# A change to a kernel

A Trainium2 kernel in Tile for eight cores. Each change is traced through the code before it is run; then its result is given, and at the end why.

## The inputs

From the reference program:

~~~python
D_MODEL = 1024
BATCH = 1
SEQ = 2048
DEPTH = 2
N_MIXERS = 2
N_GDN_LAYERS = (DEPTH + N_MIXERS - 1) // N_MIXERS
N_GLA_LAYERS = DEPTH // N_MIXERS
CHUNK = 64
CONV_K = 4
GDN_HEADS = 8
GDN_DK = 128
GDN_DV = 256
GDN_KEY = GDN_HEADS * GDN_DK
GDN_VAL = GDN_HEADS * GDN_DV
GDN_QKV = 2 * GDN_KEY + GDN_VAL
GDN_IN = GDN_QKV + GDN_VAL + 2 * GDN_HEADS
GLA_HEADS = 4
GLA_DK = 128
GLA_DV = 256
GLA_KEY = GLA_HEADS * GLA_DK
GLA_VAL = GLA_HEADS * GLA_DV
GLA_RANK = 16
GLA_GATE_NORM = 16.0
GLA_IN = 2 * GLA_KEY + 2 * GLA_VAL + GLA_RANK
DEEP_ALPHA = (2.0 * DEPTH) ** 0.25
DEEP_BETA = (8.0 * DEPTH) ** -0.25
LN_EPS = 1e-5
RMS_EPS = 1e-6
L2_EPS = 1e-6
kernel_name = "hybrid_gdn_gla_deepnorm"
_drawn_inputs = setup_float32
def setup_float32(seed: int = 0) -> dict:
    key = jax.random.key(0)
    ks = jax.random.split(key, 16)
    f32 = jnp.float32
    def nrm(k, shape, s):
        return jax.random.normal(k, shape, f32) * s
    NA, NB, D = N_GDN_LAYERS, N_GLA_LAYERS, D_MODEL
    x = nrm(ks[0], (BATCH, SEQ, D), 1.0)
    gdn_col = jnp.concatenate([jnp.ones((2 * GDN_KEY,), f32), jnp.full((GDN_VAL,), DEEP_BETA, f32),
                               jnp.ones((GDN_VAL + 2 * GDN_HEADS,), f32)])
    gdn_w_in = nrm(ks[1], (NA, D, GDN_IN), D ** -0.5) * gdn_col
    gdn_conv_w = nrm(ks[2], (NA, CONV_K, GDN_QKV), CONV_K ** -0.5)
    gdn_a_log = jnp.log(jax.random.uniform(ks[3], (NA, GDN_HEADS), f32, 1.0, 16.0))
    dt = jnp.exp(jax.random.uniform(ks[4], (NA, GDN_HEADS), f32, math.log(1e-3), math.log(1e-1)))
    gdn_dt_bias = dt + jnp.log(-jnp.expm1(-dt))
    gdn_norm_w = 1.0 + nrm(ks[5], (NA, GDN_DV), 0.02)
    gdn_w_out = nrm(ks[6], (NA, GDN_VAL, D), (GDN_VAL ** -0.5) * DEEP_BETA)
    gla_col = jnp.concatenate([jnp.ones((2 * GLA_KEY,), f32), jnp.full((GLA_VAL,), DEEP_BETA, f32),
                               jnp.ones((GLA_VAL + GLA_RANK,), f32)])
    gla_w_in = nrm(ks[7], (NB, D, GLA_IN), D ** -0.5) * gla_col
    gla_w_gk_up = nrm(ks[8], (NB, GLA_RANK, GLA_KEY), GLA_RANK ** -0.5)
    gla_b_gk = nrm(ks[9], (NB, GLA_KEY), 0.1)
    gla_norm_w = 1.0 + nrm(ks[10], (NB, GLA_DV), 0.02)
    gla_w_out = nrm(ks[11], (NB, GLA_VAL, D), (GLA_VAL ** -0.5) * DEEP_BETA)
    ln_g = 1.0 + nrm(ks[12], (DEPTH, D), 0.02)
    ln_b = nrm(ks[13], (DEPTH, D), 0.02)
    return {"x": x, "gdn_w_in": gdn_w_in, "gdn_conv_w": gdn_conv_w, "gdn_a_log": gdn_a_log,
            "gdn_dt_bias": gdn_dt_bias, "gdn_norm_w": gdn_norm_w, "gdn_w_out": gdn_w_out,
            "gla_w_in": gla_w_in, "gla_w_gk_up": gla_w_gk_up, "gla_b_gk": gla_b_gk,
            "gla_norm_w": gla_norm_w, "gla_w_out": gla_w_out, "ln_g": ln_g, "ln_b": ln_b}
def setup_float32(seed=0):
    import zlib
    import numpy as np
    out = dict(_drawn_inputs(seed))
    spreads = {}
    factors = {'gdn_norm_w': 8.0, 'gla_b_gk': 6.168, 'gla_norm_w': 8.0}
    for name, (base, spread) in spreads.items():
        noise = np.random.default_rng([zlib.crc32(name.encode()), seed]).standard_normal(out[name].shape)
        drawn = base * np.exp(spread * noise) if base else spread * noise
        out[name] = __import__('jax').numpy.asarray(drawn.astype(out[name].dtype))
    for name, factor in factors.items():
        out[name] = (out[name] * factor).astype(out[name].dtype)
    return out
def setup_inputs():
    return {k: jnp.asarray(v).astype(jnp.bfloat16) for k, v in setup_float32(0).items()}
~~~

## The kernel

This version passes the check below. Parts that the changes do not touch are left out, as marked.

~~~python
import numpy as np
import ml_dtypes
import concourse.bass as bass
import concourse.tile as tile
from concourse import mybir
from concourse.kernels.custom_comms.mesh import (
    tile_mesh_allgather_device,
    tile_mesh_alltoall_device,
)
from concourse.libnrt import PhysicalAddress, get_dma_mask_from_physical, logical_to_physical_core_id
BF = mybir.dt.bfloat16
F32 = mybir.dt.float32
F16 = mybir.dt.float16
U8 = mybir.dt.uint8
U16 = mybir.dt.uint16
AF = mybir.ActivationFunctionType
OP = mybir.AluOpType
ALPHA = 4.0 ** 0.25
GROUPS = [list(range(8))]
def input_shard_spec():
    return {}
def _consts():
# ... lines 23 to 48 left out
def kernel(tc, ins, outs):
    nc = tc.nc
    pid = nc.partition_id()
    ident, upper, lowst, masks, rm = _consts()
    bf = ml_dtypes.bfloat16
    consts = {
        "ident": nc.inline_tensor(ident.astype(bf), name="c_ident"),
        "cum": nc.inline_tensor(
            np.stack([upper, lowst, np.ones((128, 128), np.float32)], 1).astype(np.float16), name="c_cum"),
        "mask": nc.inline_tensor(masks, name="c_mask"),
        "rm": nc.inline_tensor(rm.astype(np.float16), name="c_rm"),
    }
    with (
        tc.sbuf_pool(name="wpool", bufs=1) as wp,
        tc.sbuf_pool(name="big", bufs=1) as big,
        tc.psum_pool(name="psA", bufs=3) as psA,
        tc.psum_pool(name="psR", bufs=2) as psR,
        tc.psum_pool(name="psS", bufs=1) as psS,
    ):
        run(tc, nc, ins, outs[0], pid, consts, wp, big, psA, psR, psS)
def gather_to_rank0(tc, dst, src):
    def route(logical, node):
        first = logical - logical % 8
        home = logical_to_physical_core_id(first, node, trn_type="TRN2")
        mine = logical_to_physical_core_id(logical, node, trn_type="TRN2")
        return PhysicalAddress.from_phys(home), get_dma_mask_from_physical(mine, home)
    with tc.collective(replica_groups=GROUPS, shared_outs=[dst[:]], sems=2) as cc:
        recv, passed = cc.sems
        inc = cc.remote_sem_update_broadcast(passed).ins.remote_sem_inc()
        for arm in tc.SwitchCoreId([mybir.EngineType.Pool], n=256):
            first = arm.logical - arm.logical % 8
            pa, mask = route(arm.logical, arm.node_id_4)
            total = sum(bin(route(first + i, arm.node_id_4)[1]).count("1") for i in range(8))
            cc.remote_dma(dst[:, arm.logical % 8, :], src[:], remote_sem=recv, pid=pa.pnc, routing_id=pa.rid,
                          dma_engine_mask=mask)
            if arm.logical == first:
                cc.wait_inc(recv, total, acquire=[dst[:]])
        cc.wait_inc(passed, inc, acquire=[dst[:]])
def bcast(ap, n):
    return ap.unsqueeze(1).to_broadcast([ap.shape[0], n, ap.shape[1]])
def merge(*lists):
    for l in lists:
        for u in l:
            u()
def run(tc, nc, ins, out, pid, consts, wp, big, psA, psR, psS):
    x = ins["x"]
    idb = wp.tile([128, 128], BF, name="idb")
    cum = wp.tile([128, 3, 128], F16, name="cum")
    msk = wp.tile([128, 15, 128], U16, name="msk")
    cols = wp.tile([128, 18], F32, name="cols")
    xTh = [big.tile([128, 8, 1024], BF, name=f"xT{t}", offset=16384 * t) for t in range(2)]
    w0 = big.tile([128, 8, 768], BF, name="w0", offset=32768)
    og = [None, None]
    l1 = Layer1(tc, nc, ins, out, pid, consts, wp, big, psA, psR, psS, idb, msk)
    def xs(k, a, b):
        return xTh[a // 1024][:, k, a % 1024:(b - 1) % 1024 + 1]
    win = ins["gdn_w_in"]
    conv = ins["gdn_conv_w"]
    with (
        tc.sbuf_pool(name="l0", bufs=1) as p0,
        tc.sbuf_pool(name="l0b", bufs=2) as p2,
        tc.sbuf_pool(name="l0c", bufs=3) as p3,
        tc.sbuf_pool(name="l0d", bufs=4) as p4,
        tc.sbuf_pool(name="l0e", bufs=8) as p8,
    ):
        wab = p0.tile([128, 8, 16], BF, name="wab")
        rows = p0.tile([18, 128], BF, name="rows")
        ab = p0.tile([128, 2, 8], BF, name="ab")
        EM = p0.tile([128, 16, 128], BF, name="EM")
        EB = p0.tile([128, 16, 128], BF, name="EB")
        dg = p0.tile([128, 16, 128], BF, name="dg")
        def xload(b):
            nc.sync.dma_start_transpose(out=xTh[b // 4][:, :, (b % 4) * 256:(b % 4 + 1) * 256], in_=x[0, b * 256:(b + 1) * 256, :])
        def wl(q, dst, src, n):
            q.dma_start(out=w0[:, :, dst:dst + n],
                        in_=win[0, :, bass.ds(src + pid * n, n)].rearrange("(k p) f -> p k f", p=128))
# ... lines 125 to 145 left out
        ones = p0.tile([128, 1], BF, name="ones")
        nc.vector.memset(ones[:], 1.0)
        S32 = p0.tile([128, 256], F32, name="S32")
        nc.vector.memset(S32[:], 0.0)
        half = p0.tile([128, 8], F32, name="half")
        nhalf = p0.tile([128, 8], F32, name="nhalf")
        nc.vector.memset(half[:], 0.5)
        nc.vector.memset(nhalf[:], -0.5)
        warm = p0.tile([128, 1], F32, name="warm")
        nc.gpsimd.tensor_tensor(out=warm[:], in0=half[:, 0:1], in1=half[:, 0:1], op=OP.pow)
        Ybuf = [p0.tile([128, 2, 128], BF, name=f"Y{j}") for j in range(3)]
# ... lines 157 to 159 left out
        def taps():
            ps = psA.tile([128, 18], F32, name="A")
            nc.tensor.matmul(ps[:], lhsT=rows[:], rhs=idb[0:18, 0:18], start=True, stop=True)
            nc.vector.tensor_copy(out=cols[:], in_=ps[:])
            for i in range(16):
                nc.vector.tensor_scalar(out=dg[:, i, :], in0=idb[:], scalar1=cols[:, i:i + 1], scalar2=None, op0=OP.mult)
        pv_ = nc.vector.partition_id()
        abf = p0.tile([128, 2, 8], F32, name="abf")
        ab1 = p0.tile([128, 2, 1], F32, name="ab1")
        ea = p0.tile([128, 1], F32, name="ea")
# ... lines 170 to 172 left out
        beta = p0.tile([128, 16], F32, name="beta")
        neg = p0.tile([128, 16], F32, name="neg")
        eg = p0.tile([128, 3, 16], F32, name="eg")
        gg = p0.tile([128, 16], F32, name="gg")
        g16 = p0.tile([128, 16], F16, name="g16")
        def gates(c0, c1):
            m = c1 - c0
            sl = slice(c0, c1)
            return [lambda: gates_a(c0, m, sl), lambda: gates_b(m, sl)] + [
                lambda b=b: gates_c(b) for b in range(c0, c1, 4)]
        def gates_a(c0, m, sl):
            lg = psA.tile([128, m, 16], F32, name="A")
# ... lines 185 to 188 left out
            lga = p0.tile([128, 12, 16], F32, name="lga")
            nc.vector.tensor_copy(out=lga[:, 0:m, :], in_=lg[:])
            bl = p2.tile([128, 12], F32, name="bl")
            zl = p2.tile([128, 12], F32, name="zl")
            az = p2.tile([128, 12], F32, name="az")
# ... lines 194 to 206 left out
        def gates_b(m, sl):
            gps = psA.tile([128, 3, m], F32, name="A")
            for j in range(3):
                nc.tensor.matmul(gps[:, j, :], lhsT=cum[:, j, :], rhs=g16[:, sl], start=True, stop=True)
            nc.scalar.activation(out=eg[:, :, sl], in_=gps[:], func=AF.Exp)
            nc.vector.tensor_scalar(out=neg[:, sl], in0=eg[:, 0, sl], scalar1=-1.0, scalar2=None, op0=OP.mult)
        def gates_c(b):
            gm = p2.tile([128, 4, 128], F16, name="gm")
# ... lines 215 to 217 left out
            pe = psA.tile([128, 4, 128], F32, name="A")
# ... lines 219 to 224 left out
            pb = psA.tile([128, 4, 128], F32, name="A")
# ... lines 226 to 230 left out
        def stage_p(b):
# ... lines 232 to 234 left out
            def start():
                d["pT"] = p2.tile([128, 4, 259], BF, name="pT")
                if b == 0:
                    nc.gpsimd.memset(d["pT"][:, :, 0:3], 0.0)
                else:
                    nc.gpsimd.tensor_copy(out=d["pT"][:, :, 0:3], in_=st[b - 1]["pT"][:, :, 256:259])
            def proj(f):
                def go():
                    if f == 2:
                        start()
                    pp = psA.tile([128, 2, 256], F32, name="A")
                    for i in range(2):
                        for k in range(8):
                            nc.tensor.matmul(pp[:, i, :], lhsT=w0[:, k, (f + i) * 128:(f + i + 1) * 128],
                                             rhs=xs(k, t0, t0 + 256), start=(k == 0), stop=(k == 7))
                    nc.scalar.activation(out=d["pT"][:, f:f + 2, 3:259], in_=pp[:], func=AF.Copy)
                return go
            def conv_kq():
                kq = d["kq"] = p2.tile([128, 2, 2, 128], BF, name="kq")
                pc = psA.tile([128, 2, 2, 128], F32, name="A")
                for f in range(2):
                    for j in range(4):
                        nc.tensor.matmul(pc[:, f, :, :], lhsT=dg[:, 4 * f + j, :], rhs=d["pT"][:, f, j:j + 256],
                                         start=(j == 0), stop=(j == 3))
                for f in range(2):
                    nc.scalar.activation(out=kq[:, :, 1 - f, :], in_=pc[:, f, :, :], func=AF.Silu)
            def conv_v():
                pc = psA.tile([128, 2, 256], F32, name="A")
                for i in range(2):
                    for h in range(2):
                        for j in range(4):
                            nc.tensor.matmul(pc[:, i, h * 128:(h + 1) * 128],
                                             lhsT=d["pT"][:, 2 + h, i * 128 + j:i * 128 + j + 128],
                                             rhs=dg[:, 8 + 4 * h + j, :], start=(j == 0), stop=(j == 3))
                d["vt"] = p2.tile([128, 2, 256], BF, name="vt")
                nc.scalar.activation(out=d["vt"][:], in_=pc[:], func=AF.Silu)
            def norms():
                kq = d["kq"]
                sq = p0.tile([128, 2, 2, 128], BF, name="sq")
                nc.vector.tensor_tensor(out=sq[:], in0=kq[:], in1=kq[:], op=OP.mult)
                pn = psA.tile([128, 2, 2], F32, name="A")
# ... lines 276 to 278 left out
                ss = d["ss"] = p8.tile([128, 2, 2], F32, name="ss")
                nc.vector.tensor_scalar(out=ss[:], in0=pn[:], scalar1=1e-6, scalar2=None, op0=OP.add)
                irk = p2.tile([128, 2], F32, name="irk")
                nc.gpsimd.tensor_tensor(out=irk[:], in0=ss[:, 0, :], in1=half[:, 0:2], op=OP.pow)
                cc = d["cc"] = p3.tile([128, 2], F32, name="cc")
                nc.vector.reciprocal(out=cc[:], in_=ss[:, 0, :])
                nc.vector.tensor_tensor(out=cc[:], in0=cc[:], in1=beta[:, n0:n0 + 2], op=OP.mult)
                ncc = d["ncc"] = p3.tile([128, 2], F32, name="ncc")
                nc.vector.tensor_scalar(out=ncc[:], in0=cc[:], scalar1=-1.0, scalar2=None, op0=OP.mult)
                vp = d["vp"] = p3.tile([128, 2, 256], BF, name="vp")
                for i in range(2):
                    nc.gpsimd.tensor_scalar(out=vp[:, i, :], in0=d["vt"][:, i, :], scalar1=irk[:, i:i + 1], scalar2=None, op0=OP.mult)
            def scores():
                kq = d["kq"]
                pq = psA.tile([128, 2, 2, 128], F32, name="A")
                for i in range(2):
                    nc.tensor.matmul(pq[:, i, :, :], lhsT=kq[:, i, 0, :], rhs=kq[:, i, :, :], start=True, stop=True)
                NT = d["NT"] = p2.tile([128, 2, 128], BF, name="NT")
                for i in range(2):
                    nc.vector.scalar_tensor_tensor(out=NT[:, i, :], in0=pq[:, i, 0, :], scalar=d["ncc"][:, i:i + 1],
                                                   in1=EM[:, n0 + i, :], op0=OP.mult, op1=OP.mult)
                qk = d["qk"] = p3.tile([128, 2, 128], BF, name="qk")
                nc.vector.tensor_tensor(out=qk[:], in0=pq[:, :, 1, :], in1=EM[:, n0:n0 + 2, :], op=OP.mult)
            def ktok():
                kq = d["kq"]
                pk = psA.tile([128, 2, 128], F32, name="A")
                for i in range(2):
                    nc.tensor.matmul(pk[:, i, :], lhsT=kq[:, i, 0, :], rhs=idb[:], start=True, stop=True)
                kw = d["kw"] = p3.tile([128, 2, 128], BF, name="kw")
                kd = d["kd"] = p3.tile([128, 2, 128], BF, name="kd")
# ... lines 309 to 312 left out
                qd = d["qd"] = p3.tile([128, 2, 128], BF, name="qd")
                nc.gpsimd.tensor_tensor(out=qd[:], in0=kq[:, :, 1, :], in1=EB[:, n0:n0 + 2, :], op=OP.mult)
            return [proj(2), proj(0), conv_v, conv_kq, norms, scores, ktok]
        def stage_r(b):
            d = st[b]
            units = []
            def first():
                X = d["X"] = p2.tile([128, 2, 128], BF, name="X")
                XT = d["XT"] = p3.tile([128, 2, 128], BF, name="XT")
                nc.gpsimd.tensor_copy(out=X[:], in_=bcast(idb[:], 2))
                nc.gpsimd.tensor_copy(out=XT[:], in_=bcast(idb[:], 2))
                pr = psR.tile([128, 2, 128], F32, name="R")
                for i in range(2):
                    nc.tensor.matmul(pr[:, i, :], lhsT=d["NT"][:, i, :], rhs=idb[:], start=True, stop=True)
                nc.vector.copy_predicated(XT[:], bcast(msk[:, 7, :], 2), d["NT"][:])
                nc.vector.copy_predicated(X[:], bcast(msk[:, 0, :], 2), pr[:])
            def half_of(ap, s, side):
                return ap.rearrange("p c f -> p (c f)").rearrange("p (n two s) -> p n two s", two=2, s=s)[:, :, side, :]
            def level(l):
                s = 1 << l
                nb = 64 >> l
                def ystep():
                    X, NT = d["X"], d["NT"]
                    py = psR.tile([128, 2, nb, s], F32, name="R")
                    for i in range(2):
                        nc.tensor.matmul(py[:, i, :, :], lhsT=NT[:, i, :], rhs=half_of(X[:, i:i + 1, :], s, 0),
                                         start=True, stop=True)
                    Y = d["Y"] = Ybuf[yi[0] % 3]
                    yi[0] += 1
                    nc.scalar.activation(out=half_of(Y[:], s, 0), in_=py[:].rearrange("p c n s -> p (c n) s"), func=AF.Copy)
                def xstep():
                    X, XT, Y = d["X"], d["XT"], d["Y"]
                    pt = psR.tile([128, 2, 2, nb, s], F32, name="R")
                    if l < 6:
                        for i in range(2):
                            nc.tensor.matmul(pt[:, 0, i, :, :], lhsT=XT[:, i, :], rhs=half_of(Y[:, i:i + 1, :], s, 0),
                                             start=True, stop=True)
                    for i in range(2):
                        nc.tensor.matmul(pt[:, 1, i, :, :], lhsT=Y[:, i, :], rhs=half_of(XT[:, i:i + 1, :], s, 1),
                                         start=True, stop=True)
                    mk = lambda j, side: half_of(msk[:, j:j + 1, :], s, side)
                    for i in range(2):
                        if l < 6:
                            nc.vector.copy_predicated(half_of(X[:, i:i + 1, :], s, 0), mk(l, 0), pt[:, 0, i, :, :])
                        nc.vector.copy_predicated(half_of(XT[:, i:i + 1, :], s, 1), mk(7 + l, 1), pt[:, 1, i, :, :])
                return [ystep, xstep]
# ... lines 359 to 361 left out
            def wstep():
                pw = psR.tile([128, 2, 128], F32, name="R")
                for i in range(2):
                    nc.tensor.matmul(pw[:, i, :], lhsT=d["kw"][:, i, :], rhs=d["XT"][:, i, :], start=True, stop=True)
                wT = d["wT"] = p2.tile([128, 2, 128], BF, name="wT")
                nc.scalar.activation(out=wT[:], in_=pw[:], func=AF.Copy)
# ... lines 368 to 370 left out
        def stage_s(b):
            d = st[b]
            def start():
                d["osb"] = p4.tile([128, 2, 256], BF, name="osb")
                d["so"] = p8.tile([128, 2], F32, name="so")
            def chunk_a(i):
                def go():
                    if i == 0:
                        start()
                    n = 2 * b + i
                    pv = psS.tile([128, 256], F32, name="pv")
                    nc.tensor.matmul(pv[:], lhsT=d["XT"][:, i, :], rhs=d["vp"][:, i, :], start=True, stop=(n == 0))
                    if n > 0:
                        nc.tensor.matmul(pv[:], lhsT=d["wT"][:, i, :], rhs=Sb[0][:], start=False, stop=True)
                    z = d["z"] = p2.tile([128, 256], BF, name="z")
                    nc.vector.tensor_scalar(out=z[:], in0=pv[:], scalar1=d["cc"][:, i:i + 1], scalar2=None, op0=OP.mult)
                    po = d["po"] = psS.tile([128, 256], F32, name="po")
                    if n > 0:
                        nc.tensor.matmul(po[:], lhsT=d["qd"][:, i, :], rhs=Sb[0][:], start=True, stop=False)
                return go
            def chunk_b(i):
                def go():
                    n = 2 * b + i
                    z, po = d["z"], d["po"]
                    if n < 15:
                        pS = psS.tile([128, 256], F32, name="pS")
                        nc.tensor.matmul(pS[:], lhsT=d["kd"][:, i, :], rhs=z[:], start=True, stop=True)
                        Sn = p2.tile([128, 256], BF, name="Sn")
                        nc.vector.scalar_tensor_tensor(out=Sn[:], in0=S32[:], scalar=eg[:, 2, n:n + 1], in1=pS[:],
                                                       op0=OP.mult, op1=OP.add)
                        nc.vector.scalar_tensor_tensor(out=S32[:], in0=S32[:], scalar=eg[:, 2, n:n + 1], in1=pS[:],
                                                       op0=OP.mult, op1=OP.add)
                        Sb[0] = Sn
                    nc.tensor.matmul(po[:], lhsT=d["qk"][:, i, :], rhs=z[:], start=(n == 0), stop=True)
                    nc.scalar.activation(out=d["osb"][:, i, :], in_=po[:], func=AF.Copy)
                    junk = p0.tile([128, 256], BF, name="junk")
                    nc.scalar.activation(out=junk[:], in_=po[:], func=AF.Square, accum_out=d["so"][:, i:i + 1])
                return go
            def rstd():
                t1 = p2.tile([128, 2], F32, name="t1")
                t2 = d["t2"] = p8.tile([128, 2], F32, name="t2")
                nc.vector.tensor_scalar(out=t1[:], in0=d["ss"][:, 1, :], scalar1=128e-6, scalar2=None, op0=OP.mult)
                nc.vector.scalar_tensor_tensor(out=t1[:], in0=d["so"][:], scalar=1.0 / 256, in1=t1[:], op0=OP.mult, op1=OP.add)
                nc.gpsimd.tensor_tensor(out=t2[:], in0=t1[:], in1=nhalf[:, 0:2], op=OP.pow)
            return [chunk_a(0), chunk_b(0), chunk_a(1), chunk_b(1), rstd]
        def stage_f(b):
            d = st[b]
            t0 = b * 256
            def gate():
                pp = psA.tile([128, 2, 256], F32, name="A")
                for i in range(2):
                    for k in range(8):
                        nc.tensor.matmul(pp[:, i, :], lhsT=w0[:, k, (4 + i) * 128:(5 + i) * 128],
                                         rhs=xs(k, t0, t0 + 256), start=(k == 0), stop=(k == 7))
                sg = d["sg"] = p3.tile([128, 2, 256], BF, name="sg")
                nc.scalar.activation(out=sg[:], in_=pp[:], func=AF.Silu)
            def fin():
                if b % 4 == 0:
                    og[b // 4] = wp.tile([128, 8, 2, 128], BF, name="og")
                dr = p2.tile([128, 2, 128], BF, name="dr")
                po2 = psS.tile([128, 2, 2, 128], F32, name="po")
# ... lines 432 to 453 left out
        for i in range(1, 10):
# ... lines 455 to 471 left out
            if i == 5:
# ... lines 473 to 475 left out
                early = {6 + j: u[cut[j]:cut[j + 1]] for j in range(4)}
                rest = u[cut[4]:]
        u1 = l1.units(1, og[1])
        u1[0]()
        for f in rest:
            f()
        for f in u1[1:]:
            f()
EARLY = [0, 7, 14, 24, 34]
class Layer1:
    def __init__(self, tc, nc, ins, out, pid, consts, wp, big, psA, psR, psS, idb, msk):
        self.__dict__.update(locals())
        self.rot = 0
        w = lambda shape, dt, name: wp.tile(shape, dt, name=name)
        self.rmt = w([128, 9, 128], F16, "rmt")
        self.lnr = w([128, 4, 1024], BF, "lnr")
        self.nw1 = w([128, 256], BF, "nw1")
        self.gup = w([17, 512], BF, "gup")
        self.wgl = w([128, 8, 16], BF, "wgl")
        self.nhalf = w([128, 8], F32, "nhalf1")
        self.ones = w([128, 1], F16, "ones1")
        self.glT = w([17, 128], BF, "glT")
        self.AT = w([128, 4, 128], BF, "AT")
        self.carry = w([128, 128], F32, "carry")
        nc.vector.memset(self.nhalf[:], -0.5)
        nc.vector.memset(self.ones[:], 1.0)
        nc.vector.memset(self.glT[:], 1.0)
        nc.vector.memset(self.AT[:], 0.0)
        nc.vector.memset(self.carry[:], 0.0)
        g = ins["gla_w_in"]
        rows = lambda ap: ap.rearrange("(k p) f -> p k f", p=128)
        src = [
            rows(ins["gdn_w_out"][0, 0:1024, :]), rows(ins["gdn_w_out"][0, 1024:2048, :]),
            rows(g[0, :, 0:1024]), rows(g[0, :, 1024:2048]), rows(g[0, :, 2048:3072]),
            rows(ins["gla_w_out"][0, :, :]),
        ]
        self.src = src * 2
        self.blk = []
    def load(self):
        j = len(self.blk)
        if j < len(self.src):
            t = self.big.tile([128, 8, 1024], BF, name=f"wb{j}", offset=(45056, 61440, 77824, 0)[j % 4])
            self.nc.sync.dma_start(out=t[:], in_=self.src[j])
            self.blk.append(t)
    def load_consts(self):
        q, ins = self.nc.sync, self.ins
        for i in range(2):
            q.dma_start(out=self.lnr[:, 2 * i, :], in_=ins["ln_g"][i:i + 1, :].partition_broadcast(128))
            q.dma_start(out=self.lnr[:, 2 * i + 1, :], in_=ins["ln_b"][i:i + 1, :].partition_broadcast(128))
        q.dma_start(out=self.gup[0:16, :], in_=ins["gla_w_gk_up"][0, :, :])
        q.dma_start(out=self.gup[16:17, :], in_=ins["gla_b_gk"][0:1, :])
        q.dma_start(out=self.rmt[:], in_=self.consts["rm"][:, :, :])
        q.dma_start(out=self.nw1[:], in_=ins["gla_norm_w"][0:1, :].partition_broadcast(128))
        q.dma_start(out=self.wgl[:], in_=ins["gla_w_in"][0, :, 3072:3088].rearrange("(k p) f -> p k f", p=128))
    def load_first(self):
        for _ in range(3):
            self.load()
    def ps(self, shape, dt=F32):
        if self.wide:
            pool, name = [(self.psA, "A"), (self.psR, "R"), (self.psA, "A"), (self.psS, "pv"), (self.psA, "A"),
                          (self.psR, "R"), (self.psS, "po"), (self.psS, "pS")][self.rot % 8]
            self.rot += 1
            return pool.tile(shape, dt, name=name)
        return self.psA.tile(shape, dt, name="A")
    def norm_begin(self, r, c):
        if c == 0:
            self.st = self.wp.tile([128, 2, 6], F32, name="lnst")
        self.nc.vector.bn_stats(out=self.st[:, c, :], in_=r[:, c * 512:(c + 1) * 512])
    def norm_end(self, r, li, res):
        nc = self.nc
        mv = self.wp.tile([128, 2], F32, name="lnmv")
        rs = self.wp.tile([128, 2], F32, name="lnrs")
        nc.vector.bn_aggr(out=mv[:], in_=self.st[:])
        nc.vector.tensor_scalar(out=rs[:, 0:1], in0=mv[:, 1:2], scalar1=1e-5, scalar2=None, op0=OP.add)
        nc.gpsimd.tensor_tensor(out=rs[:, 1:2], in0=rs[:, 0:1], in1=self.nhalf[:, 0:1], op=OP.pow)
        for c in range(2):
            sl = slice(c * 512, (c + 1) * 512)
            nc.vector.scalar_tensor_tensor(out=r[:, sl], in0=r[:, sl], scalar=mv[:, 0:1], in1=self.lnr[:, 2 * li, sl],
                                           op0=OP.subtract, op1=OP.mult)
        for c in range(2):
            sl = slice(c * 512, (c + 1) * 512)
            nc.vector.scalar_tensor_tensor(out=res[:, sl], in0=r[:, sl], scalar=rs[:, 1:2],
                                           in1=self.lnr[:, 2 * li + 1, sl], op0=OP.mult, op1=OP.add)
    def units(self, t, og):
        tc, nc, ins, pid, wp, big, idb, msk = self.tc, self.nc, self.ins, self.pid, self.wp, self.big, self.idb, self.msk
        W = self.blk
        base = 6 * t
        d = {}
        mk = lambda shape, dt, name: wp.tile(shape, dt, name=name)
        ps = lambda shape, dt=F32: self.ps(shape, dt)
        def exchange():
            self.wide = t == 1
            d["ogr"] = mk([128, 8, 2, 128], BF, "ogr")
            tile_mesh_alltoall_device(tc, d["ogr"][:].rearrange("p r h c -> p r (h c)"),
                                      og[:].rearrange("p r h c -> p r (h c)"), replica_groups=GROUPS)
        def outproj(half, c):
            def go():
                if half == 0 and c == 0:
                    d["xres"] = mk([128, 1024], BF, "xres")
                    nc.sync.dma_start(out=d["xres"][:], in_=ins["x"][0, bass.ds(pid * 128 + t * 1024, 128), :])
                if half == 0:
                    d["py", c] = ps([128, 512])
                py = d["py", c]
                for k in range(half * 8, half * 8 + 8):
                    nc.tensor.matmul(py[:], lhsT=d["ogr"][:, k // 2, k % 2, :],
                                     rhs=W[base + half][:, k % 8, c * 512:(c + 1) * 512], start=(k == 0), stop=(k == 15))
                if half == 1:
                    if c == 0:
                        d["r"] = mk([128, 1024], F32, "r")
                    nc.vector.scalar_tensor_tensor(out=d["r"][:, c * 512:(c + 1) * 512],
                                                   in0=d["xres"][:, c * 512:(c + 1) * 512],
                                                   scalar=ALPHA, in1=py[:], op0=OP.mult, op1=OP.add)
                    self.norm_begin(d["r"], c)
                if c == 1:
                    self.load()
            return go
        def ln1():
            d["x1"] = mk([128, 1024], BF, "x1")
            self.norm_end(d["r"], 0, d["x1"])
        def tr1():
            d["x1T"] = mk([128, 8, 128], BF, "x1T")
            for c in range(2):
                pt = ps([128, 4, 128], BF)
                for k in range(4):
                    nc.tensor.transpose(pt[:, k, :], d["x1"][:, (4 * c + k) * 128:(4 * c + k + 1) * 128], idb[:])
                if c == 0:
                    nc.scalar.activation(out=d["x1T"][:, 0:4, :], in_=pt[:], func=AF.Copy)
                else:
                    nc.vector.tensor_copy(out=d["x1T"][:, 4:8, :], in_=pt[:])
        def low():
            pl = ps([16, 128])
            for k in range(8):
                nc.tensor.matmul(pl[:], lhsT=self.wgl[:, k, :], rhs=d["x1T"][:, k, :], start=(k == 0), stop=(k == 7))
            nc.vector.tensor_copy(out=self.glT[0:16, :], in_=pl[:])
        def gk():
            pz = ps([128, 512])
            nc.tensor.matmul(pz[:], lhsT=self.glT[:], rhs=self.gup[:], start=True, stop=True)
            zz = mk([128, 1024], F32, "r")
            z, az = zz[:, 0:512], zz[:, 512:1024]
            nc.scalar.activation(out=az, in_=pz[:], func=AF.Abs)
            nc.vector.tensor_copy(out=z, in_=pz[:])
            nc.scalar.activation(out=az, in_=az, func=AF.Exp, scale=-1.0)
            nc.scalar.activation(out=az, in_=az, func=AF.Ln, bias=1.0)
            nc.vector.scalar_tensor_tensor(out=az, in0=z, scalar=0.0, in1=az, op0=OP.min, op1=OP.subtract)
            d["g16"] = mk([128, 512], F16, "g161")
            nc.vector.tensor_scalar(out=d["g16"][:], in0=az, scalar1=-60000.0, scalar2=None, op0=OP.max)
        def feat(name, off):
            def go():
                pp = ps([128, 4, 128])
                for f in range(4):
                    c0 = off + f * 128
                    for k in range(8):
                        nc.tensor.matmul(pp[:, f, :], lhsT=W[base + 2][:, k, c0:c0 + 128], rhs=d["x1T"][:, k, :],
                                         start=(k == 0), stop=(k == 7))
                d[name] = mk([128, 4, 128], BF, name)
                nc.scalar.activation(out=d[name][:], in_=pp[:], func=AF.Copy)
                if name == "qT":
                    self.load()
            return go
        def tok(name, blk, c):
            def go():
                if c == 0:
                    d[name] = mk([128, 1024], BF, name)
                pp = ps([128, 512])
                for k in range(8):
                    nc.tensor.matmul(pp[:], lhsT=d["x1T"][:, k, :], rhs=W[base + blk][:, k, c * 512:(c + 1) * 512],
                                     start=(k == 0), stop=(k == 7))
                o = d[name][:, c * 512:(c + 1) * 512]
                if blk == 3:
                    nc.scalar.activation(out=o, in_=pp[:], func=AF.Copy)
                else:
                    nc.scalar.activation(out=o, in_=pp[:], func=AF.Silu)
                    o2 = o.rearrange("p (h e) -> p h e", e=256)
                    nc.vector.tensor_tensor(out=o2, in0=o2, in1=bcast(self.nw1[:], 2), op=OP.mult)
                if c == 1:
                    self.load()
            return go
        def decay(a, e, hs):
            def go():
                if "E1" not in d:
                    d["E1"] = mk([128, 9, 512], BF, "E1")
                for h in hs:
                    pe = ps([128, 4, 128])
                    nc.tensor.matmul(pe[:, 0:e - a, :], lhsT=d["g16"][:, h * 128:(h + 1) * 128], rhs=self.rmt[:, a:e, :],
                                     start=True, stop=True)
                    nc.scalar.activation(out=d["E1"][:, a:e, h * 128:(h + 1) * 128], in_=pe[:, 0:e - a, :], func=AF.Exp,
                                         scale=1.0 / 16)
            return go
        def lay(name):
            return d[name][:].rearrange("p h c -> p (h c)")
        def state_a():
# ... lines 667 to 675 left out
            for h in range(4):
                nc.tensor.transpose(pk[:, h, :], e[:, h * 128:(h + 1) * 128], idb[:])
            d["kd"] = mk([128, 4, 128], BF, "kd1")
            nc.vector.tensor_copy(out=d["kd"][:], in_=pk[:])
        def state_b():
            ssb = d["ssend"][:, :, 0:64].bitcast(BF)
            for hp in range(2):
                pS = ps([128, 2, 256])
                for i in range(2):
                    h = 2 * hp + i
                    nc.tensor.matmul(pS[:, i, :], lhsT=d["kd"][:, h, :], rhs=d["v1"][:, h * 256:(h + 1) * 256],
                                     start=True, stop=True)
                o = ssb[:, 4 * hp:4 * hp + 4, :]
                i_ = pS[:].rearrange("p a (b c) -> p (a b) c", c=128)
                if hp == 0:
                    nc.vector.tensor_copy(out=o, in_=i_)
                else:
                    nc.scalar.activation(out=o, in_=i_, func=AF.Copy)
        def send():
            d["srecv"] = mk([128, 8, 65], F32, "srecv")
            tile_mesh_alltoall_device(tc, d["srecv"][:], d["ssend"][:], replica_groups=GROUPS)
        def qf():
            e = d["E1"][:, 7, :]
            d["qf"] = e.rearrange("p (h c) -> p h c", h=4)
            nc.vector.tensor_tensor(out=e, in0=lay("qT"), in1=e, op=OP.mult)
        def scan():
            srb = d["srecv"][:, :, 0:64].bitcast(BF)
            pre = d["pre"] = mk([128, 1024], BF, "xres")
            P = self.carry
            for m in range(8):
                nc.scalar.activation(out=pre[:, m * 128:(m + 1) * 128], in_=P[:], func=AF.Copy)
                Pn = mk([128, 128], F32, f"carry{m % 2}")
                nc.vector.scalar_tensor_tensor(out=Pn[:], in0=P[:], scalar=d["srecv"][:, m, 64:65], in1=srb[:, m, :],
                                               op0=OP.mult, op1=OP.add)
                P = Pn
            self.carry = P
        def back():
            d["Sin"] = mk([128, 8, 128], BF, "Sin")
            tile_mesh_alltoall_device(tc, d["Sin"][:], d["pre"][:].rearrange("p (r c) -> p r c", r=8), replica_groups=GROUPS)
        def level(l):
            s = 64 >> l
            v = lambda ap, side: ap.rearrange("p (n two s) -> p n two s", two=2, s=s)[:, :, side, :]
            def go():
                for (side, src) in ((0, "kT"), (1, "qT")):
                    e = v(d["E1"][:, l, :], side)
                    nc.vector.tensor_tensor(out=e, in0=v(lay(src), side), in1=e, op=OP.mult)
                pg = ps([128, 4, 128 // (2 * s), s])
                for h in range(4):
                    e = d["E1"][:, l, h * 128:(h + 1) * 128]
                    nc.tensor.matmul(pg[:, h, :, :], lhsT=e, rhs=v(e, 1), start=True, stop=True)
                mm = msk[:, 13 - l, :].rearrange("p (n two s) -> p n two s", two=2, s=s)[:, :, 1, :]
                nc.vector.copy_predicated(
                    self.AT[:].rearrange("p h (n two s) -> p h n two s", two=2, s=s)[:, :, :, 1, :],
                    mm.unsqueeze(1).to_broadcast([128, 4, 128 // (2 * s), s]), pg[:])
            return go
        def diag():
            pg = ps([128, 4, 128])
            for h in range(4):
                nc.tensor.matmul(pg[:, h, :], lhsT=d["kT"][:, h, :], rhs=d["qT"][:, h, :], start=True, stop=True)
            nc.vector.copy_predicated(self.AT[:], bcast(msk[:, 14, :], 4), pg[:])
        def outs_(hp):
            def go():
                if hp == 0:
                    d["so"] = mk([128, 4], F32, "so1")
                    d["o"] = []
                o = ps([128, 2, 256])
                d["o"].append(o)
                for i in range(2):
                    h = 2 * hp + i
                    nc.tensor.matmul(o[:, i, :], lhsT=self.AT[:, h, :], rhs=d["v1"][:, h * 256:(h + 1) * 256], start=True, stop=False)
                    nc.tensor.matmul(o[:, i, :], lhsT=d["qf"][:, h, :], rhs=d["Sin"][:, 2 * h:2 * h + 2, :], start=False, stop=True)
                    junk = mk([128, 256], BF, "junk1")
                    nc.scalar.activation(out=junk[:], in_=o[:, i, :], func=AF.Square, accum_out=d["so"][:, h:h + 1])
            return go
        def rms():
            rs = mk([128, 4], F32, "rs1")
            nc.vector.tensor_scalar(out=rs[:], in0=d["so"][:], scalar1=1.0 / 256, scalar2=128e-6, op0=OP.mult, op1=OP.add)
            nc.gpsimd.tensor_tensor(out=rs[:], in0=rs[:], in1=self.nhalf[:, 0:4], op=OP.pow)
            d["ogt"] = mk([128, 1024], BF, "xres")
            for h in range(4):
                nc.vector.scalar_tensor_tensor(out=d["ogt"][:, h * 256:(h + 1) * 256], in0=d["o"][h // 2][:, h % 2, :],
                                               scalar=rs[:, h:h + 1], in1=d["sg1"][:, h * 256:(h + 1) * 256],
                                               op0=OP.mult, op1=OP.mult)
        def tr2():
            d["oT"] = mk([128, 8, 128], BF, "x1T")
            for c in range(2):
                pt = ps([128, 4, 128], BF)
                for k in range(4):
                    nc.tensor.transpose(pt[:, k, :], d["ogt"][:, (4 * c + k) * 128:(4 * c + k + 1) * 128], idb[:])
                if c == 0:
                    nc.scalar.activation(out=d["oT"][:, 0:4, :], in_=pt[:], func=AF.Copy)
                else:
                    nc.vector.tensor_copy(out=d["oT"][:, 4:8, :], in_=pt[:])
        def proj2(c):
            def go():
                py = ps([128, 512])
                for k in range(8):
                    nc.tensor.matmul(py[:], lhsT=d["oT"][:, k, :], rhs=W[base + 5][:, k, c * 512:(c + 1) * 512],
                                     start=(k == 0), stop=(k == 7))
                if c == 0:
                    d["r"] = mk([128, 1024], F32, "r")
                nc.vector.scalar_tensor_tensor(out=d["r"][:, c * 512:(c + 1) * 512], in0=d["x1"][:, c * 512:(c + 1) * 512],
                                               scalar=ALPHA, in1=py[:], op0=OP.mult, op1=OP.add)
                self.norm_begin(d["r"], c)
                if c == 1:
                    self.load()
            return go
        def ln2():
            d["y"] = mk([128, 1024], BF, "v1")
            self.norm_end(d["r"], 1, d["y"])
        def gather():
            if t == 0:
                yall = self.yall = big.tile([128, 8, 1024], BF, name="yall", offset=16384)
                tile_mesh_allgather_device(tc, yall[:], d["y"][:], "R P F -> S P R F", replica_groups=GROUPS)
            else:
                yall = self.yall
                gather_to_rank0(tc, yall, d["y"])
            nc.sync.dma_start(
                out=self.out[0, t * 1024:(t + 1) * 1024, :].rearrange("(r p) f -> p r f", p=128), in_=yall[:])
        return [
            exchange, outproj(0, 0), outproj(0, 1), outproj(1, 0), outproj(1, 1), ln1, tr1,
            low, feat("kT", 512), gk, feat("qT", 0), tok("v1", 3, 0), tok("v1", 3, 1), decay(6, 9, range(4)),
            state_a, decay(0, 3, range(2)), state_b, decay(0, 3, range(2, 4)), send, decay(3, 6, range(2)), qf, decay(3, 6, range(2, 4)), tok("sg1", 4, 0), tok("sg1", 4, 1),
            level(0), level(1), scan, level(2), back, level(3), level(4), level(5), level(6), diag,
            outs_(0), outs_(1), rms, tr2, proj2(0), proj2(1), ln2, gather,
        ]
~~~

## The check

Each version is built for the chip and then run in the instruction-level simulator with its race detector on. The run must end, and the outputs must be finite and agree with the reference within bounds. A version can fail by a data race, a semaphore race, a deadlock, NaN or inf, wrong values, a read of memory that it has not written, or a refusal by the build. The simulator fills memory that was never written with NaN and refuses most reads of bytes that still belong to an earlier tile. Tile gives a tile its slot at its first write; tiles of one tag take their slots in the order in which the code first writes them, while other ready work may be reordered; a deadlock over slots is found when the kernel is built. The race detector takes semaphore waits and drains, with what follows from them, as order. Queue order serves between TensorE's matmuls and transposes, except in the row-tile case below; on another engine it does not order a compute instruction's write after an earlier compute instruction's read, whatever the distance. It also counts as data races, when nothing orders them, two engines on one PSUM bank and 32-partition quadrant, reads included; two matmuls from different row tiles of one tiling mode into one bank and quadrant; and two Pool instructions in which different Q7 cores both read or both write the same 16 partitions, the cores being counted from each operand's start partition. A wait on an engine's compute instruction covers its earlier compute instructions. Most reads of SBUF or PSUM bytes last written under another tensor's name are refused, padding included.

## Change 1, to the kernel above

~~~diff
--- before.py
+++ after.py
@@ -72,18 +72,23 @@
         home = logical_to_physical_core_id(first, node, trn_type="TRN2")
         mine = logical_to_physical_core_id(logical, node, trn_type="TRN2")
         return PhysicalAddress.from_phys(home), get_dma_mask_from_physical(mine, home)
-    with tc.collective(replica_groups=GROUPS, shared_outs=[dst[:]], sems=2) as cc:
-        recv, passed = cc.sems
+    w = 1024 // PIECES
+    with tc.collective(replica_groups=GROUPS, shared_outs=[dst[:]], sems=PIECES + 1) as cc:
+        passed = cc.sems[PIECES]
         inc = cc.remote_sem_update_broadcast(passed).ins.remote_sem_inc()
         for arm in tc.SwitchCoreId([mybir.EngineType.Pool], n=256):
             first = arm.logical - arm.logical % 8
             pa, mask = route(arm.logical, arm.node_id_4)
             total = sum(bin(route(first + i, arm.node_id_4)[1]).count("1") for i in range(8))
-            cc.remote_dma(dst[:, arm.logical % 8, :], src[:], remote_sem=recv, pid=pa.pnc, routing_id=pa.rid,
-                          dma_engine_mask=mask)
+            for j in range(PIECES):
+                sl = slice(j * w, (j + 1) * w)
+                cc.remote_dma(dst[:, arm.logical % 8, sl], src[:, sl], remote_sem=cc.sems[j], pid=pa.pnc,
+                              routing_id=pa.rid, dma_engine_mask=mask)
             if arm.logical == first:
-                cc.wait_inc(recv, total, acquire=[dst[:]])
-        cc.wait_inc(passed, inc, acquire=[dst[:]])
+                for j in range(PIECES):
+                    cc.wait_inc(cc.sems[j], total, acquire=[dst[:, :, j * w:(j + 1) * w]])
+        cc.wait_inc(passed, inc, acquire=[dst[:, :, 0:w]])
+PIECES = 4
 def bcast(ap, n):
     return ap.unsqueeze(1).to_broadcast([ap.shape[0], n, ap.shape[1]])
 def merge(*lists):
@@ -476,12 +481,10 @@
                 early = {6 + j: u[cut[j]:cut[j + 1]] for j in range(4)}
                 rest = u[cut[4]:]
         u1 = l1.units(1, og[1])
-        u1[0]()
-        for f in rest:
-            f()
-        for f in u1[1:]:
+        for f in u1[:1] + rest[:-HOLD] + u1[1:6] + rest[-HOLD:] + u1[6:]:
             f()
 EARLY = [0, 7, 14, 24, 34]
+HOLD = 4
 class Layer1:
     def __init__(self, tc, nc, ins, out, pid, consts, wp, big, psA, psR, psS, idb, msk):
         self.__dict__.update(locals())
@@ -548,20 +551,27 @@
         nc.vector.bn_aggr(out=mv[:], in_=self.st[:])
         nc.vector.tensor_scalar(out=rs[:, 0:1], in0=mv[:, 1:2], scalar1=1e-5, scalar2=None, op0=OP.add)
         nc.gpsimd.tensor_tensor(out=rs[:, 1:2], in0=rs[:, 0:1], in1=self.nhalf[:, 0:1], op=OP.pow)
-        for c in range(2):
-            sl = slice(c * 512, (c + 1) * 512)
-            nc.vector.scalar_tensor_tensor(out=r[:, sl], in0=r[:, sl], scalar=mv[:, 0:1], in1=self.lnr[:, 2 * li, sl],
-                                           op0=OP.subtract, op1=OP.mult)
-        for c in range(2):
-            sl = slice(c * 512, (c + 1) * 512)
-            nc.vector.scalar_tensor_tensor(out=res[:, sl], in0=r[:, sl], scalar=rs[:, 1:2],
-                                           in1=self.lnr[:, 2 * li + 1, sl], op0=OP.mult, op1=OP.add)
+        lo, hi = slice(0, 512), slice(512, 1024)
+        g, bb = self.lnr[:, 2 * li, :], self.lnr[:, 2 * li + 1, :]
+        nc.vector.scalar_tensor_tensor(out=r[:, lo], in0=r[:, lo], scalar=mv[:, 0:1], in1=g[:, lo],
+                                       op0=OP.subtract, op1=OP.mult)
+        nc.vector.scalar_tensor_tensor(out=mv[:, 1:2], in0=mv[:, 0:1], scalar=-1.0, in1=rs[:, 1:2],
+                                       op0=OP.mult, op1=OP.mult)
+        nc.scalar.activation(out=res[:, hi], in_=r[:, hi], func=AF.Identity, scale=rs[:, 1:2], bias=mv[:, 1:2])
+        nc.vector.scalar_tensor_tensor(out=res[:, lo], in0=r[:, lo], scalar=rs[:, 1:2], in1=bb[:, lo],
+                                       op0=OP.mult, op1=OP.add)
+        nc.vector.tensor_tensor(out=res[:, hi], in0=res[:, hi], in1=g[:, hi], op=OP.mult)
+        nc.vector.tensor_tensor(out=res[:, hi], in0=res[:, hi], in1=bb[:, hi], op=OP.add)
     def units(self, t, og):
         tc, nc, ins, pid, wp, big, idb, msk = self.tc, self.nc, self.ins, self.pid, self.wp, self.big, self.idb, self.msk
         W = self.blk
         base = 6 * t
         d = {}
-        mk = lambda shape, dt, name: wp.tile(shape, dt, name=name)
+        late = {"r": 32768, "x1": 36864, "xres": 38912, "sg1": 40960}
+        def mk(shape, dt, name):
+            if t == 1 and name in late:
+                return big.tile(shape, dt, name=name + "b", offset=late[name])
+            return wp.tile(shape, dt, name=name)
         ps = lambda shape, dt=F32: self.ps(shape, dt)
         def exchange():
             self.wide = t == 1
@@ -701,14 +711,20 @@
         def scan():
             srb = d["srecv"][:, :, 0:64].bitcast(BF)
             pre = d["pre"] = mk([128, 1024], BF, "xres")
-            P = self.carry
+            run_ = mk([128, 1024], F32, "r")
+            P = self.carry[:]
+            nc.scalar.activation(out=pre[:, 0:128], in_=P, func=AF.Copy)
+            last = mk([128, 128], F32, f"carry{t}")
             for m in range(8):
-                nc.scalar.activation(out=pre[:, m * 128:(m + 1) * 128], in_=P[:], func=AF.Copy)
-                Pn = mk([128, 128], F32, f"carry{m % 2}")
-                nc.vector.scalar_tensor_tensor(out=Pn[:], in0=P[:], scalar=d["srecv"][:, m, 64:65], in1=srb[:, m, :],
+                nxt = run_[:, m * 128:(m + 1) * 128] if m < 7 else last[:]
+                nc.vector.scalar_tensor_tensor(out=nxt, in0=P, scalar=d["srecv"][:, m, 64:65], in1=srb[:, m, :],
                                                op0=OP.mult, op1=OP.add)
-                P = Pn
-            self.carry = P
+                P = nxt
+                if m in (2, 4, 6):
+                    lo = {2: 0, 4: 3, 6: 5}[m]
+                    nc.scalar.activation(out=pre[:, (lo + 1) * 128:(m + 2) * 128], in_=run_[:, lo * 128:(m + 1) * 128],
+                                         func=AF.Copy)
+            self.carry = last
         def back():
             d["Sin"] = mk([128, 8, 128], BF, "Sin")
             tile_mesh_alltoall_device(tc, d["Sin"][:], d["pre"][:].rearrange("p (r c) -> p r c", r=8), replica_groups=GROUPS)
@@ -718,7 +734,8 @@
             def go():
                 for (side, src) in ((0, "kT"), (1, "qT")):
                     e = v(d["E1"][:, l, :], side)
-                    nc.vector.tensor_tensor(out=e, in0=v(lay(src), side), in1=e, op=OP.mult)
+                    eng = nc.gpsimd if side == 1 and l >= 4 else nc.vector
+                    eng.tensor_tensor(out=e, in0=v(lay(src), side), in1=e, op=OP.mult)
                 pg = ps([128, 4, 128 // (2 * s), s])
                 for h in range(4):
                     e = d["E1"][:, l, h * 128:(h + 1) * 128]
@@ -747,25 +764,30 @@
                     junk = mk([128, 256], BF, "junk1")
                     nc.scalar.activation(out=junk[:], in_=o[:, i, :], func=AF.Square, accum_out=d["so"][:, h:h + 1])
             return go
-        def rms():
-            rs = mk([128, 4], F32, "rs1")
-            nc.vector.tensor_scalar(out=rs[:], in0=d["so"][:], scalar1=1.0 / 256, scalar2=128e-6, op0=OP.mult, op1=OP.add)
-            nc.gpsimd.tensor_tensor(out=rs[:], in0=rs[:], in1=self.nhalf[:, 0:4], op=OP.pow)
-            d["ogt"] = mk([128, 1024], BF, "xres")
-            for h in range(4):
-                nc.vector.scalar_tensor_tensor(out=d["ogt"][:, h * 256:(h + 1) * 256], in0=d["o"][h // 2][:, h % 2, :],
-                                               scalar=rs[:, h:h + 1], in1=d["sg1"][:, h * 256:(h + 1) * 256],
-                                               op0=OP.mult, op1=OP.mult)
-        def tr2():
-            d["oT"] = mk([128, 8, 128], BF, "x1T")
-            for c in range(2):
+        def rms(hp):
+            def go():
+                sl = slice(2 * hp, 2 * hp + 2)
+                rs = mk([128, 2], F32, f"rs{hp}")
+                nc.vector.tensor_scalar(out=rs[:], in0=d["so"][:, sl], scalar1=1.0 / 256, scalar2=128e-6,
+                                        op0=OP.mult, op1=OP.add)
+                nc.gpsimd.tensor_tensor(out=rs[:], in0=rs[:], in1=self.nhalf[:, 0:2], op=OP.pow)
+                for i in range(2):
+                    o = d["sg1"][:, (2 * hp + i) * 256:(2 * hp + i + 1) * 256]
+                    nc.vector.scalar_tensor_tensor(out=o, in0=d["o"][hp][:, i, :], scalar=rs[:, i:i + 1], in1=o,
+                                                   op0=OP.mult, op1=OP.mult)
+            return go
+        def tr2(c):
+            def go():
+                if c == 0:
+                    d["oT"] = mk([128, 8, 128], BF, "x1T")
                 pt = ps([128, 4, 128], BF)
                 for k in range(4):
-                    nc.tensor.transpose(pt[:, k, :], d["ogt"][:, (4 * c + k) * 128:(4 * c + k + 1) * 128], idb[:])
+                    nc.tensor.transpose(pt[:, k, :], d["sg1"][:, (4 * c + k) * 128:(4 * c + k + 1) * 128], idb[:])
                 if c == 0:
                     nc.scalar.activation(out=d["oT"][:, 0:4, :], in_=pt[:], func=AF.Copy)
                 else:
                     nc.vector.tensor_copy(out=d["oT"][:, 4:8, :], in_=pt[:])
+            return go
         def proj2(c):
             def go():
                 py = ps([128, 512])
@@ -790,12 +812,15 @@
             else:
                 yall = self.yall
                 gather_to_rank0(tc, yall, d["y"])
-            nc.sync.dma_start(
-                out=self.out[0, t * 1024:(t + 1) * 1024, :].rearrange("(r p) f -> p r f", p=128), in_=yall[:])
+            n = 1 if t == 0 else PIECES
+            for j in range(n):
+                sl = slice(j * (1024 // n), (j + 1) * (1024 // n))
+                nc.sync.dma_start(
+                    out=self.out[0, t * 1024:(t + 1) * 1024, sl].rearrange("(r p) f -> p r f", p=128), in_=yall[:, :, sl])
         return [
             exchange, outproj(0, 0), outproj(0, 1), outproj(1, 0), outproj(1, 1), ln1, tr1,
             low, feat("kT", 512), gk, feat("qT", 0), tok("v1", 3, 0), tok("v1", 3, 1), decay(6, 9, range(4)),
             state_a, decay(0, 3, range(2)), state_b, decay(0, 3, range(2, 4)), send, decay(3, 6, range(2)), qf, decay(3, 6, range(2, 4)), tok("sg1", 4, 0), tok("sg1", 4, 1),
             level(0), level(1), scan, level(2), back, level(3), level(4), level(5), level(6), diag,
-            outs_(0), outs_(1), rms, tr2, proj2(0), proj2(1), ln2, gather,
+            outs_(0), outs_(1), rms(0), rms(1), tr2(0), tr2(1), proj2(0), proj2(1), ln2, gather,
         ]
~~~

### Trace

1. Hunks in order.
 - `gather_to_rank0`: four 256-column pieces, five semaphores, partial acquires.
 - `run`: order `u1[:1] + rest[:-HOLD] + u1[1:6] + rest[-HOLD:] + u1[6:]`.
 - `norm_end`: the high half goes through ScalarE, and `mv[:, 1:2]` is rewritten.
 - `mk`: for t=1, `r`, `x1`, `xres` and `sg1` move to `big` at 32768 to 43008.
 - `scan`: running states in `run_` (tag `r`), batched copies, `carry{t}`.
 - `level`: side 1 on Pool for l >= 4.
 - `rms` and `tr2`: split in two, in place on `sg1`; `ogt` goes away.
 - `gather`: four output DMAs at t=1.

2. Pieces: w = 256. Trip j=0 sends columns 0:256, j=2 sends 512:768, j=3 sends 768:1024, so 1024 columns are covered once. Each `remote_dma` increments its own `cc.sems[j]`. Can one wait be met by another piece's increments? Each semaphore gets one transfer per sender, eight senders in all, and `total` still sums eight mask popcounts. The Trainium skill's DMA page warns against two in-flight transfers sharing a count; here the pieces do not share one. The senders of one piece do share, but the wait is for the full sum.

3. Final wait: `cc.wait_inc(passed, inc, acquire=[dst[:, :, 0:w]])`. Are pieces 1 to 3 read too soon on rank 0? Each has an acquire in the rank-0 arm, `acquire=[dst[:, :, j * w:(j + 1) * w]]`, and the output DMA for that slice reads the same columns. Piece 0's DMA additionally follows `passed`, which Pool reaches after all four waits. On other ranks no sender targets the local `yall`, so those DMAs read bytes left by the first gather, under the same tile name. How the arms' acquires become dependencies on a core that skips them is builder behaviour not shown; no fault can be derived from it.

4. Reorder. The unit list has 44 entries; exchange is 0, `outs_(0)` is 34, `proj2(0)` 40, `gather` 43. `EARLY` ends at 34 and indices up to 35 are unchanged. The `cut` lines are left out, but the last four of `rest` are `proj2(0)`, `proj2(1)`, `ln2`, `gather` in any case. Second-half `outproj` and `ln1` now come before these.

5. Does the weight ring survive? Slots by j%4: 45056, 61440, 77824, 0. Loads 0 to 2 come first, then j=3 at `i == 5` in `run`, j=4 and 5 in first-half `outproj`, 6 at `qT`, 7 at `v1`, 8 at `sg1`. Previously `proj2(1)` loaded j=9. Now t=1 `outproj(0, 1)` loads j=9 into slot 1 at 61440, which holds `W[5]`, and `outproj(1, 1)` loads j=10 into slot 2 (block 6, whose readers are done). First-half `proj2` reads `W[base + 5]` = `W[5]` afterwards in code order. This is the sharpest suspicion.

6. Following it: `wb9` takes its bytes at its first write, which must wait for the release of the overlapping `wb5`, and a release depends on all accessors of the tile, `proj2` included. The DMA is therefore delayed. Does the delay close a cycle? `proj2` needs `oT`, `W[5]` and a PSUM bank; none needs `wb9`. The first reader of `wb9` is t=1 `tok("v1", 3, 0)`, after `proj2`. j=10, from t=1 `outproj(1, 1)`, takes slot 2, whose block 6 was read by t=1 `outproj(0, c)`; j=11, from `proj2(1)`, takes slot 3 after block 7. Other ready work may pass the waiting load. No cycle appears; the cost is a later load.

7. Tags in the new order. `self.st`: t=1 `norm_begin` and `ln1` finish with it before `proj2(0)` makes a new one. `lnmv` and `lnrs` likewise follow code order. `ogr` of t=1 replaces a tile whose readers are long traced. `x1T` of t=1 is made in `u1[6]`, after first-half `proj2` reads `oT`. PSUM in `ps`: the two `py` tiles of `outproj` are open together with no other allocation between, and both `outs_` tiles are consumed by `rms` before. No hold-and-wait.

8. Late offsets: r 32768+4096=36864; x1 to 38912; xres to 40960; sg1 to 43008. `w0` is 8*768*2=12288 bytes, 32768 to 45056, so all fit within it and stop below `wb` slot 0. `w0` is last read by `gate` in `stage_f`, in printed lines, before any t=1 `outproj`. `yall` ends at 32768. Each late tile is written before it is read: `xres` by DMA, `r` by both halves, `sg1` by `tok`, `x1` by `norm_end`.

9. `norm_end` by hand: the low half keeps ((r−m)g)·rs + b. `mv[:, 1:2]` becomes −m·rs; the high half is r·rs − m·rs, then times g, plus b. The algebra agrees, with extra bf16 roundings only. The rewrite of `mv[:, 1:2]` follows its reader `tensor_scalar`: it reads `rs[:, 1:2]` from Pool, which waited for that same `tensor_scalar`. The Trainium skill's ScalarE page allows [128,1] pointer scale and bias, and Identity is a table function.

10. `scan`: `pre` block 0 is the carry. m=2 copies run blocks 0:3 to pre 1:4; m=4 copies 3:5 to 4:6; m=6 copies 5:7 to 6:8. All eight are covered, and block 7 of `run_` is neither written nor read. m=7 writes `last`. At t=1 the input is `carry0` and the output `carry1`, two tags. The earlier `r` user, `gk`, has been consumed into `g16`; `proj2` takes `r` afterwards.

11. `level` on Pool: at l=4, s=4, operands are `E1` and `qT`, both SBUF bf16, from partition 0, so each Q7 core stays on its 16 partitions. VectorE writes the other side's interleaved bytes: disjoint. The matmuls read both sides and so depend on both engines. This closes.

12. `rms(0)` takes `so` columns 0:2, heads 0 and 1, columns 0:512 of `sg1`; `tr2(0)` transposes exactly those. One PSUM input only, so the VectorE rule from the Trainium skill's PSUM page holds. In place, out and in1 coincide exactly. `rs1` is now [128,2] throughout.

13. Output DMAs at t=1: slices of 256 on both sides, matching shapes; t=0 keeps a single slice.

14. Weighing: no certain fault. The riskiest new access is `wb9` over `W[5]` before `proj2`, closed by the release that counts `proj2` as an accessor of `W[base + 5]`. Next comes the partial acquire in the arms, closed by the per-piece `cc.wait_inc`. The forecast is that the version passes, with those two as the remaining doubt.

Verdict before the run: it passes the check (chance of passing: 75 in 100).

### Result

The version passed the check.

## Why change 1 passed

A near version deadlocked:

~~~text
concourse.bass_interp.DeadlockException: Deadlock detected!
Tile r_3081 (needed by I-3082, InstTensorScalarPtr from kernel.py::795) is waiting for a slot of tag 'r' (without tag= or offset=, a tile's tag is its name) of pool 'wpool' (bufs=1); all of that tag's slots are held by r_3044.
Tile x1_3060 (needed by I-3069, InstTensorScalarPtr from kernel.py::561) is waiting for a slot of tag 'x1' (without tag= or offset=, a tile's tag is its name) of pool 'wpool' (bufs=1); all of that tag's slots are held by x1_2155.
If the tiles on a line above must be live at the same time, raise bufs= for their tag or give some of them another tag.
[cut]
~~~

From that version to this one:

~~~diff
--- before.py
+++ after.py
@@ -568,5 +568,9 @@
         base = 6 * t
         d = {}
-        mk = lambda shape, dt, name: wp.tile(shape, dt, name=name)
+        late = {"r": 32768, "x1": 36864, "xres": 38912, "sg1": 40960}
+        def mk(shape, dt, name):
+            if t == 1 and name in late:
+                return big.tile(shape, dt, name=name + "b", offset=late[name])
+            return wp.tile(shape, dt, name=name)
         ps = lambda shape, dt=F32: self.ps(shape, dt)
         def exchange():
~~~

The dangerous place is the reorder `u1[:1] + rest[:-HOLD] + u1[1:6] + rest[-HOLD:] + u1[6:]`. It writes the second half's `r` and `x1` while the first half's `x1` still awaits `proj2`. `wpool` has `bufs=1`, so two tiles of one tag cannot be live together.

The near version gives both halves those slots. Its message shows `r_3081` waiting for `r_3044`, and `x1_3060` waiting for `x1_2155`. Counted from the hunk headers, line 795 of the near version is the `scalar_tensor_tensor` of `proj2`, and line 561 is the one in `norm_end` that writes `res[:, lo]`. So these are first-half `proj2` wanting `r` from second-half `outproj`, and second-half `ln1` wanting the `x1` that first-half `proj2` still reads. `r_3044` is freed only when `ln1` has run, and `ln1` needs `x1`, which closes the cycle.

The differing lines are `late` and `if t == 1 and name in late:`. They put the second half's tiles into `big` at 32768 and 36864, so neither waits for a `wpool` slot. The four tiles end at 43008, inside the former `w0` (32768 to 45056). Before the change all of `rest` ran ahead of `u1[1:]`, so one slot sufficed.

The rule of one slot per tag at `bufs=1` comes from the message and the check.

On a chip. No chip run of this version is shown, and a pass in the simulator leaves that open.

The trace in hindsight. The pass was forecast, but the deciding hazard was not named. Step 7 lists `lnst`, `lnmv`, `lnrs`, `ogr` and `x1T` for slots and omits `r` and `x1`, the two in the message. Step 6 is incomplete in "`proj2` needs `oT`, `W[5]` and a PSUM bank": the unit also makes a new `r` tile and reads `x1`, and those two are the ones in the cycle. Step 8 checks the bytes of the `late` tiles (43008 recounts) without saying that their move breaks a cycle. Step 14 ranks `wb9` first; the run settles that load without deadlock.

Step 3 is false in "which Pool reaches after all four waits": `wait_inc` by default executes nothing and holds no engine. Each output slice waits through its own acquire, and after the join for the largest count over the arms, which also closes that step's doubt about skipped arms.

Step 8's claim on when `gate` last reads `w0` rests on left-out calls of `stage_f`.

To carry over. When a reorder starts a later half's units before an earlier half's last ones, list each `bufs=1` tag that both halves write and check that no holder needs a slot whose current tile is read by a waiting unit.
